# A change to a kernel

A Trainium2 kernel in Tile. Each change is traced through the code before it is run; then its result is given, and at the end why.

## The inputs

From the reference program:

~~~python
D_MODEL = 1024
BATCH = 1
SEQ = 512
DEPTH = 1
NSA_HEADS = 16
NSA_KV_GROUPS = 2
NSA_HEADS_PER_GROUP = NSA_HEADS // NSA_KV_GROUPS
NSA_HEAD_DIM = 64
CMP_BLOCK = 32
CMP_STRIDE = 16
CMP_HIDDEN = 256
SLC_BLOCK = 64
SLC_TOPN = 16
WINDOW = 512
Q_BLOCK = 128
ROPE_THETA = 500000.0
ROPE_DIM = NSA_HEAD_DIM // 4
FORCED_SCORE = 1.0e4
RET_HEADS = 8
RET_KEY_DIM = 64
RET_VAL_DIM = 128
RET_CHUNK = 128
RET_ROPE_THETA = 10000.0
D_FF = 2816
EPS = 1e-6
GN_EPS = 1e-5
NEG_INF = -1e30
NSA_Q_W = NSA_HEADS * NSA_HEAD_DIM
NSA_KV_W = NSA_KV_GROUPS * NSA_HEAD_DIM
NSA_GATE_W = 3 * NSA_HEADS
RET_QK_W = RET_HEADS * RET_KEY_DIM
RET_V_W = RET_HEADS * RET_VAL_DIM
IN_WIDTHS = (NSA_Q_W, NSA_KV_W, NSA_KV_W, NSA_KV_W, NSA_KV_W, NSA_KV_W, NSA_KV_W,
             NSA_GATE_W, RET_QK_W, RET_QK_W, RET_V_W, RET_V_W, 2 * D_MODEL)
D_IN = sum(IN_WIDTHS)
CHUNK = 64
SB_HEADS = 8
SB_HEAD_DIM = 64
SB_WIDTH = SB_HEADS * SB_HEAD_DIM
DA_HEADS = 4
DA_HEAD_DIM = 64
N_SUB = 3
NEG = -1e30
def setup_inputs(seed=0):
    out = dict(first_inputs(seed))
    for name, value in second_inputs(seed + 1).items():
        if name != "x":
            out[name + "_2"] = value
    return out
def setup_inputs(seed=0):
    import zlib
    import numpy as np
    out = dict(_drawn_inputs(seed))
    spreads = {}
    factors = {'ffn1_norm': 5.087,
     'mix_norm': 3.817,
     'cmp_pos_emb': 15.469,
     'ret_gn_gain': 22.806,
     'ffn2_norm': 19.424,
     'final_norm': 7.937,
     'b_ada_2': 3.785,
     'da_lambda_q1_2': 64.0,
     'da_lambda_k1_2': 64.0,
     'da_subln_2': 19.064,
     'norm_pre_2': 4.032,
     'norm_post_2': 4.082,
     'da_lambda_q2_2': 8.0,
     'da_lambda_k2_2': 7.623}
    for name, (base, spread) in spreads.items():
        noise = np.random.default_rng([zlib.crc32(name.encode()), seed]).standard_normal(out[name].shape)
        drawn = base * np.exp(spread * noise) if base else spread * noise
        out[name] = __import__('jax').numpy.asarray(drawn.astype(out[name].dtype))
    for name, factor in factors.items():
        out[name] = (out[name] * factor).astype(out[name].dtype)
    return out
~~~

## The kernel

This version passes the check below. Parts that the changes do not touch are left out, as marked.

~~~python
import math
from contextlib import ExitStack
from itertools import chain, islice
import numpy as np
import concourse.bass as bass
import concourse.tile as tile
from concourse import mybir
F32 = mybir.dt.float32
F32R = mybir.dt.float32r
AF = mybir.ActivationFunctionType
ALU = mybir.AluOpType
AX = mybir.AxisListType.X
P = 128
S = 512
D = 1024
KD = D // P
NT = S // P
FT = 22
CHUNKS = ((0, 8), (8, 8), (16, 6))
NEG = -1e30
# ... lines 21 to 26 stand in the diff
GATES = (0, 2, 1, 2, 1, 3, 1, 4)
BANKS = {"mm": 2, "S": 2, "T": 2, "o": 2}
LAMBDA_INIT = 0.8 - 0.6 * math.exp(0.0)
VC = {}
_n = 0
for _name, _w in (("ffn1_norm", 8), ("mix_norm", 8), ("gn", 8), ("ffn2_norm", 8), ("final_norm", 8),
                  ("c", 8), ("b_ada", 72), ("npre", 24), ("npost", 24), ("subln", 1),
                  ("lam", 4), ("pos", 16)):
    VC[_name] = _n
    _n += _w
NVEC = _n
SWAP8 = [i + 8 if i < 8 else i - 8 if i < 16 else i for i in range(32)]
SWAP16 = [(i + 16) % 32 for i in range(32)]
def drain(gen):
    for _ in gen:
        pass
def then(gen, f, *args):
    yield from gen
    f(*args)
    yield
class Emit:
    def __init__(self, ctx, tc, ins, out, dbg=None, stop=None):
        self.ctx, self.tc, self.nc, self.a, self.out = ctx, tc, tc.nc, ins, out
        self.dbg, self.stop = dbg or {}, stop
        e = ctx.enter_context
        self.const = e(tc.tile_pool(name="const", bufs=1))
        self.w = e(tc.tile_pool(name="w", bufs=1))
        self.hp = e(tc.tile_pool(name="hp", bufs=1))
        self.dram = e(tc.tile_pool(name="dram", bufs=1, space=bass.MemoryType.DRAM))
        self.psum = e(tc.tile_pool(name="psum", bufs=1, space=bass.MemoryType.PSUM))
    def sbuf(self, name):
        return self.tc.tile_pool(name=name, bufs=1)
    def bank(self, tag="mm", shape=(P, S), name="ps"):
        return self.psum.tile(list(shape), F32, tag=tag, name=name, bufs=BANKS[tag])
    def dump(self, name, t):
# ... lines 62 to 67 left out
    def constants(self):
# ... lines 69 to 74 left out
        self.eps, self.gneps, self.one = c[:, 0:1], c[:, 1:2], c[:, 2:3]
# ... lines 76 to 86 left out
        self.cols = self.const.tile([P, 7, KD], F32, tag="cols", name="cols")
    def v(self, name, i=0, n=1):
        return self.vec[:, VC[name] + i:VC[name] + i + n]
    def split(self, hi, lo, src):
        self.nc.scalar.copy(hi, src)
        self.nc.vector.tensor_sub(lo, src, hi.bitcast(F32))
    def slab(self, src, n=D, keep=None):
        raw = self.w.tile([P, D], F32, tag="wr", name="wr", bufs=4)
        self.nc.sync.dma_start(raw[:, :n], src.rearrange("p k c -> p (k c)") if len(src.shape) == 3 else src)
        if keep is None:
            hi = self.w.tile([P, D], F32R, tag="wh", name="wh", bufs=3)[:, :n]
            lo = self.w.tile([P, D], F32R, tag="wl", name="wl", bufs=3)[:, :n]
        else:
            hi, lo = keep
        self.split(hi, lo, raw[:, :n])
        return hi, lo
    def mm3(self, ps, wl, hs, cols=FULL, m=P, kmajor=False, out0=0):
        n, (c0, c1) = len(hs), cols
        passes = ((0, 0), (1, 0), (0, 1))
        seq = [(a, b, i) for i in range(n) for a, b in passes] if kmajor else \
            [(a, b, i) for a, b in passes for i in range(n)]
        for k, (a, b, i) in enumerate(seq):
            self.nc.tensor.matmul(ps[:m, c0 - out0:c1 - out0], wl[a][:, i * m:(i + 1) * m], hs[i][b][:, c0:c1],
                                  start=k == 0, stop=k == 3 * n - 1)
    def block_units(self, src, hs, box, n=D, m=P):
        ps, w = self.bank("mm"), self.slab(src, n)
        k = 0
        for a, b in ((0, 0), (1, 0), (0, 1)):
            for i in range(KD):
                self.nc.tensor.matmul(ps[:m], w[a][:, i * m:(i + 1) * m], hs[i][b], start=k == 0, stop=k == 23)
                k += 1
                if k % UNIT == 0 and k < 24:
                    yield
        box.append(ps)
    def block(self, src, hs, tag="mm"):
# ... lines 122 to 133 stand in the diff
        first = key not in accs
        if first:
            accs[key] = self.nrm.tile([P, 256], F32, tag="sqa", name="sqa", bufs=2)[:, :n]
        sq = accs[key] if first else self.nrm.tile([P, 256], F32, tag="sq", name="sq", bufs=2)[:, :n]
        self.nc.scalar.activation(sq, src, AF.Square, scale=scale)
        if not first:
            self.nc.vector.tensor_add(accs[key], accs[key], sq)
    def mean(self, accs, key):
        a = accs[key]
        ps = self.bank("o", name="ms")[:, :a.shape[-1]]
        self.nc.tensor.matmul(ps, self.ones_d, a, start=True, stop=True)
        return ps
# ... lines 146 to 153 stand in the diff
        r = pool.tile([P, S], F32, tag="gr", name="gr", bufs=1)
        nc.scalar.activation(r, src, AF.Square)
        yield
        ps = self.bank("o", name="ms")
        nc.tensor.matmul(ps, self.ones_p, r, start=True, stop=True)
        nc.scalar.activation(r, ps, AF.Ln, bias=eps)
        nc.scalar.activation(r, r, AF.Exp, scale=-0.5)
        return r
    def new_h(self):
        return [(self.hp.tile([P, S], F32R, tag="h", name="hh", bufs=16),
                 self.hp.tile([P, S], F32R, tag="h", name="hl", bufs=16)) for _ in range(KD)]
    def put_h(self, h, c, src, col, r, shift=None):
        nc = self.nc
        t = self.nrm.tile([P, 256], F32, tag="nt", name="nt", bufs=2)[:, :c[1] - c[0]]
        nc.vector.scalar_tensor_tensor(t, src, col, r, op0=ALU.mult, op1=ALU.mult)
        hi, lo = h[0][:, c[0]:c[1]], h[1][:, c[0]:c[1]]
        if shift is None:
            self.split(hi, lo, t)
# ... lines 172 to 178 stand in the diff
            s = pool.tile([P, S], F32, tag="silu", name="silu", bufs=2)
            nc.scalar.activation(s, pg, AF.Silu)
            nc.vector.tensor_mul(s, s, pu)
            hl = (pool.tile([P, S], F32R, tag="act", name="ah", bufs=18),
                  pool.tile([P, S], F32R, tag="act", name="al", bufs=18))
            self.split(*hl, s)
            acts[f] = hl
# ... lines 186 to 201 stand in the diff
                if filler:
                    filler(pool, f)
            hl = [acts[f] for f in range(f0, f0 + nf)]
            n = nf * P
            if c < len(CHUNKS) - 1:
                for ob in range(KD):
                    ps = self.bank("mm" if ob % 2 else "S")
                    self.mm3(ps, self.slab(a[wd][ob][:, f0:f0 + nf, :], n), hl, kmajor=True)
                    down(ob, ps, FULL, c)
            else:
                ws = []
                for ob in range(KD):
# ... lines 214 to 222 stand in the diff
                take(ob, ps, cols)
            finish(cols)
    def tiles(self, pool, tag, n=KD):
        return [pool.tile([P, S], F32, tag=tag, name=tag, bufs=n) for _ in range(n)]
    def next_norm1(self, xs, gname, after=None):
        h, accs = self.new_h(), {}
        def take(ob, ps, cols):
            x = xs[ob][:, cols[0]:cols[1]]
            self.nc.vector.scalar_tensor_tensor(x, ps, 0.5, x, op0=ALU.mult, op1=ALU.add)
            self.acc(accs, cols, x)
        def finish(cols):
            r = self.root(self.mean(accs, cols))
            for d in range(KD):
                x = xs[d][:, cols[0]:cols[1]]
                self.put_h(h[d], cols, x, self.v(gname, d), r)
                if after:
                    after(d, cols)
        return h, take, finish
    def next_final(self, xs):
        nc = self.nc
        h, accs = self.new_h(), {}
        def take(ob, ps, cols):
            x = xs[ob][:, cols[0]:cols[1]]
            nc.vector.scalar_tensor_tensor(x, ps, 0.5, x, op0=ALU.mult, op1=ALU.add)
            self.acc(accs, (cols, 0), x)
            self.acc(accs, (cols, 1), x, self.v("final_norm", ob))
        def finish(cols):
            n = cols[1] - cols[0]
            r1 = self.root(self.mean(accs, (cols, 0)))
            m2 = self.mean(accs, (cols, 1))
            t = self.nrm.tile([P, 256], F32, tag="nt", name="nt", bufs=2)[:, :n]
            nc.vector.tensor_mul(t, m2, r1)
            nc.vector.tensor_mul(t, t, r1)
            r2 = self.root(t)
            nc.vector.tensor_mul(r2, r2, r1)
            for d in range(KD):
                self.put_h(h[d], cols, xs[d][:, cols[0]:cols[1]], self.cols[:, 6, d:d + 1], r2,
                           self.shift[:, 0, d:d + 1])
            for d in range(KD):
                x = xs[d][:, cols[0]:cols[1]]
                nc.vector.scalar_tensor_tensor(x, x, self.v("final_norm", d), r1, op0=ALU.mult, op1=ALU.mult)
        return h, take, finish
    def next_post(self, xs, ys, i, nxt, evac, out=None):
        nc = self.nc
        h, accs = (None if nxt is None else self.new_h()), {}
        def take(ob, ps, cols):
            y = ys[ob][:, cols[0]:cols[1]]
            evac(y, ps)
            self.acc(accs, (cols, 0), y)
        def finish(cols):
            r = self.root(self.mean(accs, (cols, 0)))
            for d in range(KD):
                x, y = xs[d][:, cols[0]:cols[1]], ys[d][:, cols[0]:cols[1]]
                nc.vector.scalar_tensor_tensor(y, y, self.post[:, i, d:d + 1], r, op0=ALU.mult, op1=ALU.mult)
                nc.vector.tensor_add(x, x, y)
                if nxt is None:
# ... lines 279 to 281 left out
            if nxt is None:
                return
            r = self.root(self.mean(accs, (cols, 1)))
            for d in range(KD):
                self.put_h(h[d], cols, xs[d][:, cols[0]:cols[1]], self.pre[:, nxt, d:d + 1], r,
                           self.shift[:, nxt, d:d + 1])
        return h, take, finish
    def vnat_units(self, src, hs, box):
        banks = [self.bank("mm", (P, 2, 256), "pv") for _ in range(2)]
        w = [self.slab(src[kh]) for kh in range(2)]
        for i in range(NT):
            n = 0
            for a, b in ((0, 0), (0, 1), (1, 0)):
                for k in range(KD):
                    self.nc.tensor.matmul(banks[i // 2][:, i % 2, :], hs[k][a][:, i * P:(i + 1) * P],
# ... lines 297 to 301 left out
        box.append(banks)
    def vsplit(self, pool, banks, tag, bufs):
        hi = pool.tile([P, NT, 256], F32R, tag=tag, name=tag + "h", bufs=bufs)
        lo = pool.tile([P, NT, 256], F32R, tag=tag, name=tag + "l", bufs=bufs)
        for b in range(2):
            self.split(hi[:, 2 * b:2 * b + 2, :], lo[:, 2 * b:2 * b + 2, :], banks[b])
        return hi, lo
    def vpairs(self, pool, banks, tag):
        t = pool.tile([P, NT, 4, 2, 64], F32R, tag=tag, name=tag, bufs=1)
        for b in range(2):
            v = t[:, 2 * b:2 * b + 2]
            self.split(v[:, :, :, 0], v[:, :, :, 1], banks[b].rearrange("p i (g c) -> p i g c", c=64))
# ... lines 314 to 323 left out
    def stack_k(self, pool, src, tag, bufs, heads=(0, 1)):
# ... lines 325 to 342 left out
    def evac(self, pool, ps, scale=1.0, tag="ev", bufs=2):
        t = pool.tile([P, S], F32, tag=tag, name=tag, bufs=bufs)
        self.nc.scalar.mul(t, ps, scale)
        return t
    def tri(self, pool, tag, bufs, dt=F32):
        a = pool.tile([P, 1280], dt, tag=tag, name=tag, bufs=bufs)
        return [a[:, OFFQ[i]:OFFQ[i] + P * (i + 1)] for i in range(NT)]
    def tri_t(self, pool, tag, bufs, dt=F32R):
        a = pool.tile([P, 1280], dt, tag=tag, name=tag, bufs=bufs)
        return [a[:, OFFK[j]:OFFK[j] + S - P * j] for j in range(NT)], a
    def transposes(self, pool, pv, js, tag):
# ... lines 354 to 357 left out
        for j in js:
            n = S - j * P
            ps = self.bank("T", name="pT")
# ... lines 361 to 370 left out
    def pv_block(self, o, vhl, col, m, pt, j, first=True, last=True):
        for k, (a, b) in enumerate(((0, 0), (0, 1), (1, 0))):
            self.nc.tensor.matmul(o[:m, j * P:S], vhl[a][:, j, col:col + m], pt[b],
                                  start=first and j + k == 0, stop=last and j + k == NT + 1)
    def pv_pairs(self, o, v, g, pt, j, first=True, last=True):
        for k in range(2):
            self.nc.tensor.matmul(o[:, j * P:S], v[:, j, g].rearrange("p a c -> p (a c)"), pt[k],
                                  start=first and j + k == 0, stop=last and j + k == NT)
# ... lines 379 to 382 left out
    def softmax_block(self, pool, i, q, kh, kl, mask, den, pv):
        nc = self.nc
        n = P * (i + 1)
        ps = self.bank("S", name="pS")
# ... lines 387 to 389 left out
        nc.vector.tensor_tensor_reduce(out=pv[i], in0=ps[:, :n], in1=mask[:, 384 - P * i:512],
                                       op0=ALU.add, op1=ALU.min, scale=-1.0, scalar=3e38, accum_out=mx)
        nc.scalar.activation(pv[i], pv[i], AF.Exp, bias=mx, scale=-1.0, accum_out=den[:, i:i + 1])
    def scores_t(self, j, k, q, bank="S"):
        n = S - j * P
        ps = self.bank(bank, name="pS")
# ... lines 396 to 399 left out
    def compress(self, pool, src, w1, box):
# ... lines 401 to 416 left out
        ps = self.bank("o", name="pc")
# ... lines 418 to 423 left out
                                     w[b][:, t * 256:(t + 1) * 256], start=k == 0, stop=k == 47)
                    k += 1
            yield
        hid = pool.tile([64, 256], F32, tag="hid", name="hid", bufs=1)
        th = pool.tile([64, 256], F32, tag="th", name="th", bufs=1)
        nc.scalar.copy(hid, ps[:64, :256])
        nc.vector.tensor_mul(th, hid, hid)
        nc.vector.tensor_scalar(th, th, 0.044715, 1.0, op0=ALU.mult, op1=ALU.add)
        nc.vector.tensor_mul(th, th, hid)
        nc.scalar.activation(th, th, AF.Tanh, scale=math.sqrt(2.0 / math.pi))
        nc.vector.scalar_tensor_tensor(hid, th, 1.0, hid, op0=ALU.add, op1=ALU.mult)
        yield
        yield
        pt = self.bank("T", name="pT")
        for i in range(2):
            nc.tensor.transpose(pt[:, i * 64:(i + 1) * 64], hid[:, i * P:(i + 1) * P], self.ident[:64, :64])
        box.append(pt)
    def nsa_consts(self, pool):
        nc, a = self.nc, self.a
        N = self.N = {}
        for nm, shape in (("rope_c", [S]), ("rope_s", [S]), ("mask", [S]), ("cmask", [2, NT, 32])):
            N[nm] = pool.tile([P] + shape, F32, tag=nm, name=nm)
            nc.sync.dma_start(N[nm], a[nm])
        for nm in ("kch", "kcl"):
            N[nm] = pool.tile([P, 2, 96], F32R, tag=nm, name=nm)
            nc.vector.memset(N[nm].bitcast(F32), 0.0)
        N["vc"] = pool.tile([P, 4, 2, 64], F32R, tag="vc", name="vc")
        N["gs"] = pool.tile([P, NT, 48], F32, tag="gs", name="gs")
    def nsa_kv(self, pool, ip, hs):
        nc, a, N = self.nc, self.a, self.N
        rcs = ip.tile([P, 2, 64], F32, tag="rcs", name="rcs")
        nc.sync.dma_start(rcs, a["rope_cmp"])
        self.pos2 = ip.tile([P, 2, 16], F32, tag="pos2", name="pos2")
        nc.sync.dma_start(self.pos2, a["pos2"])
        w2 = ip.tile([P, 2, P], F32, tag="w2", name="w2", bufs=1)
# ... lines 459 to 465 stand in the diff
        for nm, b in (("slc", 2), ("win", 3)):
            t = self.evac(ip, self.block(a["w_kv"][b], hs), bufs=3)
            N[nm] = pool.tile([P, S], F32, tag="kraw", name="kraw", bufs=2)
            self.rope(ip, t, N["rope_c"], N["rope_s"], SWAP8, N[nm])
        yield from ck
        pk = box.pop()
        cv = self.compress(ip, vc_t, "cmp_v_w1", box)
        next(cv)
        ht = ip.tile([P, 2, 64], F32, tag="ht", name="ht", bufs=1)
        nc.scalar.mul(ht, pk[:, :P].rearrange("p (k n) -> p k n", k=2), 0.5)
        yield
        ps = self.bank("o", name="pc")
        for i in range(2):
            nc.tensor.matmul(ps[:, :64], w2[:, i, :], ht[:, i, :], start=i == 0, stop=i == 1)
        kc0 = ip.tile([P, 64], F32, tag="kc0", name="kc0", bufs=1)
        nc.scalar.copy(kc0, ps[:, :64])
        self.rope(ip, kc0, rcs[:, 0, :], rcs[:, 1, :], SWAP8, kc0)
        self.split(N["kch"][:, :, 32:64], N["kcl"][:, :, 32:64], kc0.rearrange("p (g n) -> p g n", g=2))
        yield from cv
        pt = box.pop()
        hv = ip.tile([P, 2, 2, 2, 2, 2, 32], F32, tag="hv", name="hv", bufs=1)
        nc.gpsimd.memset(hv, 0.0)
        ptv = pt[:, :P].rearrange("p (k g n) -> p k g n", k=2, g=2)
        for e in range(2):
            for r in range(2):
                nc.scalar.mul(hv[:, :, :, e, r, e, :], ptv, 0.5)
        yield
        ps = self.bank("o", name="pc")
        for g in range(2):
            for e in range(2):
                o = ps[:, (2 * g + e) * 64:(2 * g + e + 1) * 64]
                for i in range(2):
                    nc.tensor.matmul(o, hv[:, i, g, e].rearrange("p r h n -> p (r h n)"), w2v[:, i, :],
                                     start=i == 0, stop=i == 1, skip_group_check=True)
        self.split(N["vc"][:, :, 0], N["vc"][:, :, 1], ps[:, :256].rearrange("p (g c) -> p g c", c=64))
    def nsa_gates(self, ip, hs):
# ... lines 502 to 504 left out
        gt = ip.tile([48, S], F32, tag="gat", name="gat", bufs=1)
        nc.scalar.activation(gt, box.pop()[:48], AF.Tanh, scale=0.5)
        yield
        pt = self.bank("T", name="pT")
# ... lines 509 to 517 left out
    def nsa_q(self, pool, hs, p):
        N, box = self.N, []
        yield from self.block_units(self.a["w_q"][p], hs, box)
        q0 = self.evac(pool, box.pop(), 0.125)
# ... lines 522 to 524 left out
    def nsa_cmp(self, pool, p):
# ... lines 526 to 528 left out
        ps = self.bank("S", name="pS")
# ... lines 530 to 538 left out
        pt = self.bank("T", name="pT")
# ... lines 540 to 548 left out
        nc.scalar.activation(pc, pc, AF.Exp)
# ... lines 550 to 553 left out
        nc.vector.reciprocal(st[:, 1], st[:, 1])
# ... lines 555 to 558 left out
        pt = self.bank("T", name="pT")
# ... lines 560 to 566 left out
    def nsa_scores(self, pool, h, box):
# ... lines 568 to 570 left out
        for br, nm in enumerate(("slc", "win")):
# ... lines 572 to 578 left out
            nc.vector.reciprocal(den, den)
# ... lines 580 to 584 left out
    def nsa_values(self, pool, h, pvs, ao):
        N = self.N
# ... lines 587 to 589 left out
        o = self.bank("o", name="po")
        self.nc.tensor.matmul(o, N["vc"][:, 2 * g + e].rearrange("p a c -> p (a c)"), N["pct"],
                              start=True, stop=False)
        for br, js in ((0, (2, 3)), (1, (0, 1)), (1, (2, 3)), (None, None)):
# ... lines 594 to 596 left out
            if br is not None:
# ... lines 598 to 600 left out
    def nsa_stream(self, pool, base, put):
        N = self.N
# ... lines 603 to 627 left out
    def ret_proj(self, pool, hs, t):
# ... lines 629 to 635 left out
        q0 = self.evac(pool, box.pop())
# ... lines 637 to 640 left out
        k0 = self.evac(pool, box.pop())
# ... lines 642 to 645 left out
        banks = box.pop()
        vf = pool.tile([P, NT, 2, P], F32, tag="vf", name="vf", bufs=1)
        st = pool.tile([P, NT, 2], F32, tag="rst", name="rst", bufs=2)
        for b in range(2):
            nc.scalar.copy(vf[:, 2 * b:2 * b + 2].rearrange("p i e c -> p i (e c)"), banks[b])
# ... lines 651 to 659 left out
    def ret_gate(self, pool, hs, h):
# ... lines 661 to 664 left out
        nc.scalar.activation(tg, pg, AF.Tanh, scale=0.5)
# ... lines 666 to 668 left out
    def ret_head(self, pool, h, put):
# ... lines 670 to 672 left out
        for j in range(NT):
            hl = self.pt_tile(pool, "rp", 2, S - j * P)
            self.split(*hl, self.scores_t(j, k, q))
            for part in hl:
                d = part[:, 0:P]
                nc.gpsimd.tensor_mul(d, d.bitcast(F32), self.causal)
            if j == 0:
                o = self.bank("o", name="po")
# ... lines 681 to 683 left out
            prev = hl
# ... lines 685 to 694 left out
    def gate(self, pool, dst, wg, ob, hs, bufs=2):
        box = []
        yield from self.block_units(self.a[wg][ob], hs, box)
        t = pool.tile([P, S], F32, tag="gt", name="gt", bufs=bufs)
        self.nc.scalar.activation(t, box.pop(), AF.Tanh, scale=0.5)
        self.nc.sync.dma_start(dst[ob], t)
        yield
    def merge(self, pool, name, na, nb, src_a, src_b, wa, wb, ga, gb, fused=False):
        nc, a = self.nc, self.a
        mids = []
        n_in = 2 * (na + nb)
        def sp(ip, n, src):
            out = []
            for i in range(n):
                t = src(ip, i)
                hl = (ip.tile([P, S], F32R, tag="in", name="inh", bufs=n_in),
                      ip.tile([P, S], F32R, tag="in", name="inl", bufs=n_in))
                self.split(*hl, t)
                out.append(hl)
            return out
        with self.sbuf(name + "i") as ip:
            def gated(w, hl, g, ob, bank):
                t = ip.tile([P, S], F32, tag="mt", name="mt", bufs=3)
                nc.sync.dma_start(t, g[ob])
                ps = self.bank(bank)
                self.mm3(ps, w, hl, kmajor=True)
                nc.vector.scalar_tensor_tensor(t, t, 1.0, ps, op0=ALU.add, op1=ALU.mult)
                return t
            ah, bh = sp(ip, na, src_a), sp(ip, nb, src_b)
            for ob in range(KD):
                w1 = self.slab(a[wa][ob])
                if fused:
                    n = na * P
                    w1, w2 = (w1[0][:, :n], w1[1][:, :n]), (w1[0][:, n:], w1[1][:, n:])
                ta = gated(w1, ah, ga, ob, "mm")
                if not fused:
                    w2 = self.slab(a[wb][ob])
                tb = gated(w2, bh, gb, ob, "S")
                nc.vector.tensor_add(ta, ta, tb)
                hl = (pool.tile([P, S], F32R, tag="mid", name="midh", bufs=2 * KD),
                      pool.tile([P, S], F32R, tag="mid", name="midl", bufs=2 * KD))
# ... lines 736 to 742 stand in the diff
                keep = None
# ... lines 744 to 750 stand in the diff
        def put_a(p, t):
            nc.sync.dma_start(da[p], t)
        def put_r(h, t):
            nc.sync.dma_start(dr[h], t)
        with self.sbuf("mx1") as pool:
            gates = chain.from_iterable(self.gate(pool, d, w, ob, hs) for ob in range(KD)
                                        for d, w in ((ga, "w_gma"), (gr, "w_gmr")))
            self.causal = pool.tile([P, P], F32, tag="causal", name="causal")
            nc.sync.dma_start(self.causal, a["causal"])
            self.nsa_consts(pool)
            with self.sbuf("mx1i") as ip:
                fill = chain(self.nsa_v(pool, hs), self.nsa_gates(ip, hs), self.nsa_q(pool, hs, 0))
                for _ in self.nsa_kv(pool, ip, hs):
                    next(fill, None)
                drain(fill)
            with self.sbuf("mx1w") as wp:
                att = self.nsa_stream(wp, pool, put_a)
                for p in range(8):
                    q = self.nsa_q(pool, hs, p + 1) if p < 7 else ()
                    own = islice(gates, 4 * GATES[p])
                    if p % 2 == 0:
                        fill, ret = chain(q, self.ret_proj(pool, hs, p // 2), own), iter(())
                    else:
                        fill = chain(self.ret_gate(pool, hs, p - 1), q, self.ret_gate(pool, hs, p), own)
                        ret = chain(self.ret_head(pool, p - 1, put_r), self.ret_head(pool, p, put_r))
                    for s in range(24):
                        next(att)
                        next(fill, None)
                        if s % 3:
                            next(ret, None)
                    drain(fill)
                    drain(ret)
                for _ in att:
                    next(gates, None)
                drain(gates)
        return da, dr, ga, gr
    def ada(self, pool, n):
# ... lines 788 to 796 left out
        for b in range(2):
            ps = self.bank("S", (P, NT, P), "pa")
# ... lines 799 to 803 left out
    def ada_cols(self):
        nc = self.nc
        m = self.mod.rearrange("p (i k d) -> p i k d", i=3, k=3)
        self.pre, self.post = self.cols[:, 0:3], self.cols[:, 3:6]
        nc.vector.scalar_tensor_tensor(self.pre, m[:, :, 1], 1.0,
# ... lines 809 to 813 left out
        nc.vector.tensor_mul(self.cols[:, 6], self.pre[:, 0], self.v("final_norm", 0, 8))
        self.shift = m[:, :, 0]
    def stick_consts(self, pool):
        nc = self.nc
        N = self.N = {}
# ... lines 819 to 826 left out
    def sb_qk(self, pool, hs, t, pre=None):
        a, N, box = self.a, self.N, []
        if pre:
            box.append(pre[0])
        else:
            yield from self.block_units(a["w_qa_2"][t], hs, box)
        qq = self.stack_q(pool, self.evac(pool, box.pop(), 0.125), "sq", 4)
        yield
        if pre:
            box.append(pre[1])
        else:
            yield from self.block_units(a["w_ka_2"][t], hs, box)
        kk = self.stack_k(pool, self.evac(pool, box.pop()), "sk", 4)
# ... lines 840 to 850 left out
    def sb_scores(self, pool, h):
# ... lines 852 to 860 left out
        nc.scalar.activation(sp, sp, AF.Exp)
        nc.scalar.activation(sp, sp, AF.Ln, bias=self.one)
# ... lines 863 to 870 left out
    def sb_sums(self, pool, h):
        nc, N = self.nc, self.N
        zt, z, sph, spl = N["z", h]
        for b in range(NT):
            n = S - b * P
            ps = self.bank("T", name="pS")
            k, last = 0, 2 * (NT - b) - 1
            for j in range(b, NT):
                for part in (sph, spl):
                    nc.tensor.matmul(ps[:, (j - b) * P:n], N["tri"] if j == b else N["one"], part[j],
                                     start=k == 0, stop=k == last)
# ... lines 882 to 886 left out
        nc.scalar.activation(z, z, AF.Exp)
        (wh, h1), (wl, l1) = self.tri_t(pool, "swh", 1), self.tri_t(pool, "swl", 1)
        self.split(h1, l1, z)
        N["w", h] = wh, wl
        yield
    def sb_values(self, h, ya):
        wh, wl = self.N["w", h]
        o = self.bank("o", name="po")
        for j in range(NT):
            self.pv_pairs(o, self.N["sv", h // 4], h % 4, (wh[j], wl[j]), j)
# ... lines 897 to 916 left out
    def diff_consts(self, pool):
# ... lines 918 to 921 left out
        ps = self.bank("o", name="pl")
        nc.tensor.matmul(ps[:, :2], self.ones, lm[:, 0:2], start=True, stop=True)
        nc.scalar.activation(lm[:, 0:2], ps[:, :2], AF.Exp)
# ... lines 925 to 927 left out
    def da_qk(self, pool, hs, t):
        a, N, box = self.a, self.N, []
        yield from self.block_units(a["w_qd_2"][t], hs, box)
        qq = self.stack_q(pool, self.evac(pool, box.pop(), 0.125), "dq", 2)
        yield
        yield from self.block_units(a["w_kd_2"][t], hs, box)
        kk = self.stack_k(pool, self.evac(pool, box.pop()), "dk", 4)
        N["da", t] = qq, kk
        yield
    def da_head(self, pool, t, put):
        nc, lm, N = self.nc, self.lm, self.N
        bias = pool.tile([P, S], F32, tag="bias", name="bias", bufs=1)
        nc.sync.dma_start(bias, self.a["da_bias"][t])
# ... lines 941 to 943 left out
        for c in range(2):
            pvs.append(self.tri(pool, "p", 2))
            for i in range(NT):
                self.softmax_block(pool, i, qq[c], *kk[c], bias, den[:, c], pvs[c])
                if i % 2:
                    yield
        nc.vector.reciprocal(den, den)
        nc.vector.tensor_scalar(den[:, 1], den[:, 1], lm[:, 2:3], None, op0=ALU.mult)
        for i in range(NT):
            nc.vector.tensor_scalar(pvs[0][i], pvs[0][i], den[:, 0, i:i + 1], None, op0=ALU.mult)
            nc.vector.scalar_tensor_tensor(pvs[0][i], pvs[1][i], den[:, 1, i:i + 1], pvs[0][i],
                                           op0=ALU.mult, op1=ALU.add)
        yield
        pt = self.transposes(pool, pvs[0], (0, 1), "pt")
        yield
        o = self.bank("o", name="po")
        v, m = N["dv", t // 2], (t % 2) * P
        for j in pt:
            self.pv_block(o, v, m, P, pt[j], j)
        pt = self.transposes(pool, pvs[0], (2, 3), "pt")
        yield
        for j in pt:
            self.pv_block(o, v, m, P, pt[j], j)
        of = pool.tile([P, S], F32, tag="of", name="of", bufs=1)
        nc.scalar.copy(of, o)
        yield
        r = yield from self.root_of(pool, of, self.eps)
        nc.vector.scalar_tensor_tensor(of, of, lm[:, 3:4], r, op0=ALU.mult, op1=ALU.mult)
        put(t, of)
        yield
    def mixer2(self, hs):
        nc, a = self.nc, self.a
        da, dr = (self.dram.tile([4, P, S], F32, tag="y" + n, name="y" + n) for n in "ad")
        ga, gd = (self.dram.tile([KD, P, S], F32, tag="e" + n, name="e" + n) for n in "ad")
        with self.sbuf("mx2") as pool:
            self.stick_consts(pool)
# ... lines 980 to 986 stand in the diff
            def dv(t):
                return self.v_group(pool, hs, a["w_vd_2"][t], ("dv", t))
            def sq(t):
                return self.sb_qk(pool, hs, t)
            def dq(t):
                return self.da_qk(pool, hs, t)
            def g(n):
                return islice(gates, 4 * n)
            plan = [(dq(0), sv(0)), (sq(1), dv(0)), (dq(1), g(2)), (sq(2), g(2)), (dq(2), g(1)),
                    (sq(3), sv(1), dv(1)), (dq(3), g(1)), (g(4),), (g(4),), (g(2),)]
            sb = self.sb_stream(pool, lambda t, y: nc.sync.dma_start(da[t], y))
            dd = iter(())
            for r in range(10):
                units = [8, 8, 8, 8, 8, 8, 8, 8, 8, 8][r]
                fill = chain(*plan[r])
                if r % 2 == 1 and r < 9:
                    drain(dd)
                    dd = self.da_head(pool, r // 2, lambda t, y: nc.sync.dma_start(dr[t], y))
                for s in range(7):
                    next(sb)
                    next(fill, None)
                    if s in (1, 2, 4, 6, 5):
                        next(dd, None)
                    next(fill, None)
                    if s < 2 or r == 5:
                        next(fill, None)
                drain(fill)
            drain(sb)
            drain(dd)
            drain(gates)
        return da, dr, ga, gd
    def reload(self, d):
        def src(ip, i):
            t = ip.tile([P, S], F32, tag="back", name="back", bufs=2)
            self.nc.sync.dma_start(t, d[i])
            return t
        return src
    def emit_out(self, ts):
        for i in range(KD):
            self.nc.sync.dma_start(self.out[i], ts[i])
    def run(self):
        nc, a = self.nc, self.a
        with self.sbuf("x1") as xp:
            self.nrm = xp
            xs = self.tiles(xp, "x")
            for c in HALVES:
                for i in range(KD):
                    nc.sync.dma_start(xs[i][:, c[0]:c[1]], a["x"][i][:, c[0]:c[1]])
            self.constants()
            h0, accs = self.new_h(), {}
            for c in HALVES:
                for d in range(KD):
                    self.acc(accs, c, xs[d][:, c[0]:c[1]])
                r = self.root(self.mean(accs, c))
                for d in range(KD):
                    self.put_h(h0[d], c, xs[d][:, c[0]:c[1]], self.v("ffn1_norm", d), r)
            dx = self.dram.tile([KD, P, S], F32, tag="dx", name="dx")
            def spill(d, c):
                nc.sync.dma_start(dx[d][:, c[0]:c[1]], xs[d][:, c[0]:c[1]])
# ... lines 1046 to 1052 stand in the diff
            for i in range(KD):
                nc.sync.dma_start(xs[i], dx[i])
            with self.sbuf("n1") as self.nrm:
                with self.sbuf("m1") as pool:
# ... lines 1057 to 1063 stand in the diff
                            self.ada(pool, f // 2)
                        if f == 18:
                            self.ada_cols()
# ... lines 1067 to 1075 stand in the diff
                    mids = self.merge(pool, "m2", 4, 4, self.reload(da), self.reload(dr),
# ... lines 1077 to 1091 stand in the diff
        def down(ob, ps, cols, c):
            if c == 0:
                nc.scalar.copy(ys[ob], ps)
            elif cols == FULL:
                nc.vector.tensor_add(ys[ob], ys[ob], ps)
            else:
# ... lines 1098 to 1104 stand in the diff
    if cols is not None:
        w = w[:, cols]
    k, n = w.shape
    return np.ascontiguousarray(w.reshape(k // P, P, n // P, P).transpose(2, 1, 0, 3))
def pack_nat(w):
    w = np.asarray(w)
    n = w.shape[1] // 256
    return np.ascontiguousarray(
        w.reshape(2, 4, P, n, 256).transpose(3, 0, 2, 1, 4).reshape(n, 2, P, 1024))
def cols(v):
    return np.asarray(v).reshape(-1, P).T
def pad_col(v):
    v = np.asarray(v).reshape(-1)
    out = np.zeros((P, 1), v.dtype)
    out[:v.size, 0] = v
    return out
def rope_tables(pos, rot, theta):
    half = rot // 2
    fr = np.float32(theta) ** (-(np.arange(half, dtype=np.float32) * np.float32(2.0) / np.float32(rot)))
    ang = (np.asarray(pos, np.float32)[:, None] * fr[None, :].astype(np.float32)).astype(np.float32)
    return np.cos(ang.astype(np.float64)), np.sin(ang.astype(np.float64))
def shape_constants():
    out = {}
    out["ident"] = np.eye(P, dtype=np.float32)
    def nsa(pos):
        c, s = rope_tables(pos, 16, 500000.0)
        ct = np.ones((64, len(pos)))
        st = np.zeros((64, len(pos)))
        ct[0:8], ct[8:16] = c.T, c.T
        st[0:8], st[8:16] = -s.T, s.T
        return np.tile(ct, (2, 1)).astype(np.float32), np.tile(st, (2, 1)).astype(np.float32)
    out["rope_c"], out["rope_s"] = nsa(np.arange(S))
    c, s = nsa(np.tile(np.arange(32) * 16 + 31, 2))
    out["rope_cmp"] = np.stack([c, s], 1)
    kk = np.arange(S) - 384
# ... lines 1140 to 1154 left out
    ct, st = c[:, f].T, np.where(d < 32, -1.0, 1.0)[:, None] * s[:, f].T
# ... lines 1156 to 1166 left out
def layout(i):
    g = {k: np.asarray(v) for k, v in i.items()}
    out = shape_constants()
    out["x"] = np.ascontiguousarray(g["x"][0].T.reshape(KD, P, S))
# ... lines 1171 to 1177 left out
    for k in (1, 2):
        for n in ("gate", "up", "down"):
            out[f"ffn{k}_w_{n}"] = pack(g[f"ffn{k}_w_{n}"][0])
# ... lines 1181 to 1184 left out
    out["w_kv"] = pack(np.concatenate([kc, vc, ks, kw], 1))
# ... lines 1186 to 1201 left out
    out["w_out"] = pack(g["w_out"][0])
    out["w_ada"] = np.ascontiguousarray(g["w_ada_2"][0].reshape(KD, P, 9, D).transpose(2, 0, 1, 3))
    for k in (1, 2):
        for n in ("gate", "up", "down"):
            out[f"ffn{k}_w_{n}_2"] = pack(g[f"ffn{k}_w_{n}_2"][0])
# ... lines 1207 to 1209 left out
    out["w_qa_2"], out["w_ka_2"], out["w_va_2"] = pack(qa), pack(ka), pack_nat(va)
# ... lines 1211 to 1213 left out
    out["w_out_2"] = pack(g["w_out_2"][0])
    return out
def kernel(**inputs):
# ... lines 1217 to 1227 left out
    return np.ascontiguousarray(got.reshape(D, S).T)[None]
~~~

## The check

Each version is built for the chip and then run in the instruction-level simulator with its race detector on. The run must end, and the outputs must be finite and agree with the reference within bounds. A version can fail by a data race, a semaphore race, a deadlock, NaN or inf, wrong values, a read of memory that it has not written, or a refusal by the build. The simulator fills memory that was never written with NaN and refuses most reads of bytes that still belong to an earlier tile. Tile gives a tile its slot at its first write; tiles of one tag take their slots in the order in which the code first writes them, while other ready work may be reordered; a deadlock over slots is found when the kernel is built.

## Change 1, to the kernel above

~~~diff
--- before.py
+++ after.py
@@ -21,6 +21,9 @@
 BIG = 1e30
 FULL = (0, S)
 HALVES = ((0, 256), (256, 512))
+THIRDS = ((0, 256), (256, 384), (384, 512))
+CUTS = {"x": HALVES, "mx1": HALVES, "f2": HALVES, "fb1": HALVES, "mx2": THIRDS, "fb2": THIRDS, "end": THIRDS}
+SPLIT = {"x": 1, "f2": 3, "fb1": 3, "fb2": 3}
 OFFQ = (0, 128, 384, 768)
 OFFK = (0, 512, 896, 1152)
 UNIT = 6
@@ -122,12 +125,12 @@
         ps = self.bank(tag)
         self.mm3(ps, self.slab(src), hs)
         return ps
-    def blocks_by_halves(self, srcs, hs, keep=None):
+    def blocks_by_pieces(self, srcs, hs, cuts, keep=None):
         w = [self.slab(s, keep=keep[i] if keep and i < len(keep) else None) for i, s in enumerate(srcs)]
-        banks = [self.bank("mm" if i < 2 else "S") for i in range(len(srcs))]
-        for c in HALVES:
+        banks = [self.bank(("mm", "S", "T")[i // 2]) for i in range(len(srcs))]
+        for c in cuts:
             for ps, wl in zip(banks, w):
-                self.mm3(ps, wl, hs, cols=c)
+                self.mm3(ps, wl, hs, cols=c, kmajor=True)
         return banks
     def acc(self, accs, key, src, scale=1.0):
         n = src.shape[-1]
@@ -146,8 +149,8 @@
     def root(self, ps, eps=None):
         n = ps.shape[-1]
         r = self.nrm.tile([P, 256], F32, tag="rstd", name="rstd", bufs=3)[:, :n]
-        self.nc.scalar.activation(r, ps, AF.Ln, bias=self.eps if eps is None else eps)
-        self.nc.scalar.activation(r, r, AF.Exp, scale=-0.5)
+        self.nc.scalar.activation(r, ps, AF.Sqrt, bias=self.eps if eps is None else eps)
+        self.nc.vector.reciprocal(r, r)
         return r
     def root_of(self, pool, src, eps):
         nc = self.nc
@@ -172,7 +175,7 @@
         else:
             nc.scalar.activation(hi, t, AF.Identity, bias=shift)
             nc.vector.scalar_tensor_tensor(lo, t, shift, hi.bitcast(F32), op0=ALU.add, op1=ALU.subtract)
-    def ffn(self, pool, hs, wg, wu, wd, down, finish, filler=None, nsplit=1):
+    def ffn(self, pool, hs, wg, wu, wd, down, finish, first, last, filler=None):
         nc, a = self.nc, self.a
         acts = {}
         def act(f, pg, pu):
@@ -186,16 +189,19 @@
         def kept(n):
             t = pool.tile([P, 3072], F32R, tag="wk", name="wk", bufs=4)
             return [t[:, i * n:(i + 1) * n] for i in range(3072 // n)]
-        done = 0
+        nsplit, done = SPLIT[first], 0
         for c, (f0, nf) in enumerate(CHUNKS):
             if c == 0:
                 keep = None
                 if nsplit > 1:
                     parts = kept(D) + kept(D)
                     keep = [(parts[2 * i], parts[2 * i + 1]) for i in range(3)]
-                banks = self.blocks_by_halves([a[w][f] for f in range(nsplit) for w in (wg, wu)], hs, keep)
+                banks = self.blocks_by_pieces([a[w][f] for f in range(nsplit) for w in (wg, wu)], hs,
+                                              CUTS[first], keep)
                 for f in range(nsplit):
                     act(f, banks[2 * f], banks[2 * f + 1])
+                    if filler:
+                        filler(pool, f)
                 done = nsplit
             for f in range(max(f0, done), f0 + nf):
                 act(f, self.block(a[wg][f], hs), self.block(a[wu][f], hs, "S"))
@@ -214,9 +220,9 @@
                     if ob % 2 == 0:
                         parts = kept(n)
                     ws.append(self.slab(a[wd][ob][:, f0:f0 + nf, :], n, parts[2 * (ob % 2):2 * (ob % 2) + 2]))
-                self.last_products(ws, hl, lambda ob, ps, cols: down(ob, ps, cols, c), finish)
-    def last_products(self, ws, hl, take, finish):
-        for cols in HALVES:
+                self.last_products(ws, hl, lambda ob, ps, cols: down(ob, ps, cols, c), finish, CUTS[last])
+    def last_products(self, ws, hl, take, finish, cuts):
+        for cols in cuts:
             for ob in range(KD):
                 ps = self.bank("mm" if ob % 2 else "S")[:, :cols[1] - cols[0]]
                 self.mm3(ps, ws[ob], hl, cols=cols, kmajor=True, out0=cols[0])
@@ -459,7 +465,8 @@
         nc.sync.dma_start(w2, a["cmp_k_w2"])
         w2v = ip.tile([P, 2, 64], F32, tag="w2v", name="w2v", bufs=1)
         nc.sync.dma_start(w2v, a["cmp_v_w2"])
-        kc_t, vc_t = (self.evac(ip, b, bufs=3) for b in self.blocks_by_halves([a["w_kv"][0], a["w_kv"][1]], hs))
+        kc_t, vc_t = (self.evac(ip, b, bufs=3) for b in self.blocks_by_pieces([a["w_kv"][0], a["w_kv"][1]], hs,
+                                                                            CUTS["mx1"]))
         box = []
         ck = self.compress(ip, kc_t, "cmp_k_w1", box)
         next(ck)
@@ -736,7 +743,7 @@
                 self.split(*hl, ta)
                 mids.append(hl)
         return mids
-    def out_products(self, name, wout, mids, take, finish):
+    def out_products(self, name, wout, mids, take, finish, last):
         with self.sbuf(name) as pool:
             ws = []
             for ob in range(KD):
@@ -744,7 +751,7 @@
                 if ob < KD - 1:
                     keep = [pool.tile([P, D], F32R, tag="wo", name="wo", bufs=2 * KD - 2) for _ in range(2)]
                 ws.append(self.slab(self.a[wout][ob], keep=keep))
-            self.last_products(ws, mids, take, finish)
+            self.last_products(ws, mids, take, finish, CUTS[last])
     def mixer1(self, hs):
         nc, a = self.nc, self.a
         da, dr, ga, gr = (self.dram.tile([KD, P, S], F32, tag="d" + n, name="d" + n) for n in ("a", "r", "ga", "gr"))
@@ -980,7 +987,7 @@
             self.diff_consts(pool)
             gates = chain.from_iterable(self.gate(pool, d, w, ob, hs, 1) for ob in range(KD)
                                         for d, w in ((ga, "w_ga_2"), (gd, "w_gd_2")))
-            pre = self.blocks_by_halves([a["w_qa_2"][0], a["w_ka_2"][0]], hs)
+            pre = self.blocks_by_pieces([a["w_qa_2"][0], a["w_ka_2"][0]], hs, CUTS["mx2"])
             drain(self.sb_qk(pool, hs, 0, pre))
             def sv(t):
                 return self.v_group(pool, hs, a["w_va_2"][t], ("sv", t))
@@ -1046,7 +1053,7 @@
             h1, take, finish = self.next_norm1(xs, "mix_norm", spill)
             with self.sbuf("f1") as pool:
                 self.ffn(pool, h0, "ffn1_w_gate", "ffn1_w_up", "ffn1_w_down",
-                         lambda ob, ps, cols, c: self.down1(xs, take, ob, ps, cols, c), finish)
+                         lambda ob, ps, cols, c: self.down1(xs, take, ob, ps, cols, c), finish, "x", "mx1")
         da, dr, ga, gr = self.mixer1(h1)
         with self.sbuf("x2") as xp:
             xs = self.tiles(xp, "x")
@@ -1057,7 +1064,7 @@
                     mids = self.merge(pool, "m1", 8, 8, self.reload(da), self.reload(dr),
                                       "w_branch_nsa", "w_branch_ret", ga, gr)
                     h2, take, finish = self.next_norm1(xs, "ffn2_norm")
-                    self.out_products("m1o", "w_out", mids, take, finish)
+                    self.out_products("m1o", "w_out", mids, take, finish, "f2")
                 with self.sbuf("f2") as pool:
                     def filler(pool, f):
                         if f % 2 == 1 and f < 18:
@@ -1067,9 +1074,10 @@
                     self.shift = self.mod.rearrange("p (i k d) -> p i k d", i=3, k=3)[:, :, 0]
                     h3, take3, finish3 = self.next_final(xs)
                     self.ffn(pool, h2, "ffn2_w_gate", "ffn2_w_up", "ffn2_w_down",
-                             lambda ob, ps, cols, c: self.down1(xs, take3, ob, ps, cols, c), finish3, filler)
+                             lambda ob, ps, cols, c: self.down1(xs, take3, ob, ps, cols, c), finish3,
+                             "f2", "fb1", filler)
                 with self.sbuf("y1") as yp:
-                    h4 = self.ffn_ada(yp, xs, h3, 0, 1, 1)
+                    h4 = self.ffn_ada(yp, xs, h3, 0, 1, 1, "fb1", "mx2")
             da, dr, ga, gr = self.mixer2(h4)
             with self.sbuf("n2") as self.nrm:
                 with self.sbuf("m2") as pool:
@@ -1077,15 +1085,15 @@
                                       "w_br_2", None, ga, gr, fused=True)
                     ys = self.tiles(pool, "y")
                     h5, take, finish = self.next_post(xs, ys, 1, 2, lambda y, ps: nc.scalar.mul(y, ps, 0.5))
-                    self.out_products("m2o", "w_out_2", mids, take, finish)
+                    self.out_products("m2o", "w_out_2", mids, take, finish, "fb2")
                 with self.sbuf("y2") as yp:
-                    self.ffn_ada(yp, xs, h5, 2, 2, None)
+                    self.ffn_ada(yp, xs, h5, 2, 2, None, "fb2", "end")
     def down1(self, xs, take, ob, ps, cols, c):
         if cols == FULL:
             self.nc.vector.scalar_tensor_tensor(xs[ob], ps, 0.5, xs[ob], op0=ALU.mult, op1=ALU.add)
         else:
             take(ob, ps, cols)
-    def ffn_ada(self, yp, xs, hs, i, k, nxt):
+    def ffn_ada(self, yp, xs, hs, i, k, nxt, first, last):
         nc = self.nc
         ys = self.tiles(yp, "y")
         h, take, finish = self.next_post(xs, ys, i, nxt, lambda y, ps: nc.vector.tensor_add(y, y, ps), self.out)
@@ -1098,7 +1106,7 @@
                 take(ob, ps, cols)
         with self.sbuf(f"fb{k}") as pool:
             self.ffn(pool, hs, f"ffn{k}_w_gate_2", f"ffn{k}_w_up_2", f"ffn{k}_w_down_2", down, finish,
-                     nsplit=2 if i else 1)
+                     first, last)
         return h
 def pack(w, cols=None):
     w = np.asarray(w)
~~~

### Trace

1. The hunks, in order.
 - Constants: `THIRDS`, `CUTS` and `SPLIT` are added.
 - `blocks_by_halves` becomes `blocks_by_pieces`: bank tag by `("mm", "S", "T")[i // 2]`, pieces from `cuts`, `kmajor=True`.
 - `root`: Ln and Exp become a ScalarE Sqrt and a VectorE `reciprocal` on tile `rstd`.
 - `ffn` signature: `first, last, filler=None`, and `nsplit` goes.
 - `ffn` body: `nsplit` from `SPLIT[first]`, cuts from `CUTS[first]`, filler also called for the split blocks.
 - `last_products` takes `cuts`.
 - `nsa_kv`: two sources with `CUTS["mx1"]`.
 - `out_products` takes `last`.
 - `mixer2`: `pre` with `CUTS["mx2"]`.
 - `run` and `ffn_ada`: the new arguments.

2. Names and arguments. `SPLIT[first]` is read with "x", "f2", "fb1" and "fb2", all present. `CUTS` is read with those four and with "mx1", "mx2" and "end", all present. The f2 call passes `finish3, "f2", "fb1", filler`, which matches `down, finish, first, last, filler`. `ffn_ada(yp, xs, h3, 0, 1, 1, "fb1", "mx2")` and `ffn_ada(yp, xs, h5, 2, 2, None, "fb2", "end")` match `i, k, nxt, first, last`. Both calls of `last_products` carry cuts, and both calls of `out_products` carry a key. No printed call has the old form.

3. Banks in the split. With `nsplit` 3 there are six sources: i = 0, 1 take "mm", 2, 3 take "S", 4, 5 take "T". `BANKS` gives two of each, so every tile has its own slot. With two sources (x, `nsa_kv`, `mixer2`) both are "mm", as before. Together with "o" the tags make 2+2+2+2 = 8 banks, the PSUM capacity. Could a seventh tile be needed before one is freed? `act(f, banks[2 * f], banks[2 * f + 1])` drains them in order f = 0, 1, 2, and the six matmul streams ask for no other bank.

4. Slabs in the split. `parts = kept(D) + kept(D)`: `3072 // 1024` is 3, so there are six slices and three (hi, lo) pairs, for i = 0, 1, 2. Sources 3, 4 and 5 take `wh` and `wl`, each `bufs=3`. All six weights must live through every piece, and exactly three of `wh` are wanted. Source 5 takes the third slot, and no fourth is requested before the matmuls are written. `wr` has 4 slots for six raws, but each raw is free after `self.split(hi, lo, raw[:, :n])`, which needs nothing from the matmuls. No cycle is formed.

5. Second use of `wk`. The last chunk has nf = 6, n = 768 and `3072 // 768` = 4, so `kept(n)` is called at ob = 0, 2, 4, 6: four more tiles after the first two, in four slots. Tiles 3 and 4 find free slots. Tiles 5 and 6 wait for the two of chunk 0, whose last readers are the split matmuls, long before. At ob = 0 the slices are parts[0:2], at ob = 1 parts[2:4]. In SBUF, `wk` with `bufs=4` already had its size in each ffn pool, because the last chunk makes four such tiles. f2 and fb1 add no new tag, so there is no growth.

6. Accumulation groups. One trip for THIRDS: c = (0, 256) on banks 0 to 5, then (256, 384), then (384, 512). Each `mm3` runs 24 matmuls with `start=k == 0` and `stop=k == 3 * n - 1`. Does the start at (256, 384) harm columns 0 to 255? The Trainium skill's PSUM page says that the first matmul clears `has_written` bits over the 2 KiB bank and not its data, and that a second open group in the bank would be damaged. Here the first group has had its 24th matmul before the next starts in that bank, and groups between them go to other banks. TensorE matmuls complete in program order. The data of columns 0 to 255 stay.

7. `kmajor=True`. The sequence is (0,0), (1,0), (0,1) for i = 0, then i = 1, up to 7. The same 24 products enter the same sum, and only rounding order alters. `wl[a]` and `hs[i][b]` are indexed as before.

8. `last_products` with THIRDS. For (384, 512), `ps = self.bank(...)[:, :128]`, and `mm3` writes `ps[:m, 384 - 384:512 - 384]` = 0:128 and reads `hs[i][b][:, 384:512]`. Widths agree. Is a 128-wide F32R moving operand new? `pv_block` at j = 3 writes `o[:m, 384:512]` from F32R operands, also 128 wide; and 128 is within the 512 limit. In `take`, `y = ys[ob][:, cols[0]:cols[1]]` is 128 wide, as is `ps`.

9. `acc`, `mean` and `put_h` at width 128. `acc` slices `sqa` and `sq` to `n = src.shape[-1]`; `mean` slices its bank by `a.shape[-1]`; `root` uses `ps.shape[-1]`; `put_h` uses `c[1] - c[0]`. The tiles are 256 wide and no piece exceeds 256. `sqa` has two slots: piece 0 of `next_post` uses keys (cols, 0) and (cols, 1), each last read by its `mean` matmul. Piece 1's first accumulator follows the first of those, so three pieces recycle without a cycle. `next_final` runs with "fb1", which is HALVES.

10. Coverage. THIRDS joins 0 to 256, 256 to 384 and 384 to 512 with no gap, so every column of the new `h` and of `ys` is written before `mixer2` and fb2. The h tag has 16 slots and one generation fills all 16. The new h is first written in `finish`, after all 22 gate and up blocks have read the old one. After m2o, the old h was last read inside `mixer2`. Lines 279 to 281, which deal with the last output, are left out; they lie in code already driven by `cols`.

11. `root`. Sqrt computes sqrt(ps + eps) with `bias=self.eps`, a [P, 1] column, and `nc.vector.reciprocal(r, r)` works in place in SBUF, the same form as `nc.vector.reciprocal(den, den)`. Is the argument ever negative? `mean` sums squares, and in `next_final` `t` is m2 times r1 twice, non-negative; eps is positive, so no zero divisor arises. The Trainium skill's ScalarE page advises exactly VectorE's reciprocal in place of the Rsqrt table, gives Sqrt a loose budget, and measures 58 ULP against 165 for exp. `rstd` has 3 slots; at most `r1` and `r2` live together. Table loads are placed by the compiler where a function needs one, so alternation with Tanh costs only time.

12. Filler. For f2, calls now come at f = 0, 1, 2 in the split and then at 3 to 21. `if f % 2 == 1 and f < 18` runs `ada(pool, 0)` at f = 1 and n = 1 to 8 at 3 to 17; f = 0 and 2 do nothing, and f = 18 runs `ada_cols`. Each n occurs once. At f = 1, `ada` asks for "S" in `ps = self.bank("S", (P, NT, P), "pa")` twice. Are those slots free while banks 4 and 5 are still full? `act(1, banks[2], banks[3])` stands before the filler and is the last reader of both S banks; the remaining pair is in "T". The printed part of `ada` asks only for "S"; lines 788 to 796 are left out and not judged. Had the filler run before `act(1)`, it would wait on a later reader; here that reader comes first. `self.cols[:, 6, ...]` and `self.shift` are read in `finish3`, after f = 18.

13. Weighing. No fault was found. The riskiest new access is the six-bank split with the filler inside it. Slots close by `("mm", "S", "T")[i // 2]` against `BANKS`, three `keep` pairs plus three `wh`, and `act` before `filler`. The new norm closes by positive eps and the in-place reciprocal. What remains is rounding in the new norm and the unseen lines of `ada` and `next_post`. The forecast is that the version passes.

Verdict before the run: it passes the check (chance of passing: 88 in 100).

### Result

The version passed the check.

## Why change 1 passed

A near version read memory that it had not written, or went out of bounds:

~~~text
RuntimeError: Attempt to read data for sbuf tensor mod_112 (id: 20) accessed memory that's uninitialized
~~~

From that version to this one:

~~~diff
--- before.py
+++ after.py
@@ -201,4 +201,6 @@
                 for f in range(nsplit):
                     act(f, banks[2 * f], banks[2 * f + 1])
+                    if filler:
+                        filler(pool, f)
                 done = nsplit
             for f in range(max(f0, done), f0 + nf):
~~~

The easiest break is the adaptive modulation. `filler` in the f2 pool runs `self.ada(pool, f // 2)` only when `if f % 2 == 1 and f < 18`, so the nine calls for n = 0 to 8 fall on f = 1, 3, ..., 17. `SPLIT["f2"]` is now 3, and `done = nsplit` makes the later loop start at f = 3. In the kernel before the change, that call used nsplit 1, so the loop itself reached f = 1.

The change keeps the n = 0 call by writing `if filler:` / `filler(pool, f)` inside the split loop. It stands after `act(f, banks[2 * f], banks[2 * f + 1])`, so at f = 1 the two "S" banks already have their readers when `ada` asks for `self.bank("S", (P, NT, P), "pa")`.

The near version lacks only those two lines. `ada(pool, 0)` was then never called, and the run stopped with a read of `mod_112` that was "uninitialized". The writes in `ada` are not printed. Likely the missing part is the first shift, and the reader is `ada_cols` or `put_h` through `self.shift[:, 0, d:d + 1]`; the message names only the tensor.

The deciding rule comes from the code and the check: each part of `mod` must be written before it is read. The six banks fit because `("mm", "S", "T")[i // 2]` asks for two of each tag, as `BANKS` holds.

On a chip. No chip run of this version is shown, and a pass in the simulator leaves that open.

The trace in hindsight. Step 12 decided it: it counted the filler at f = 1 and n = 1 to 8 at f = 3 to 17, and placed the S drain before the filler. It did not say that missing calls would leave `mod` unwritten.

Step 11 is false in "advises exactly VectorE's reciprocal in place of the Rsqrt table": the ScalarE page names the reciprocal followed by a Sqrt ACTIVATE, while the code takes Sqrt first and the reciprocal second.

The result settles, for the simulator and its bounds, the rounding of the new norm and the unseen lines of `ada` and `next_post`. Step 10 (the last output), step 12 (the body of `ada`) and step 8 (the F32R type of the `pv_block` operands) leaned on left-out lines.

To carry over. When a change moves loop trips into a separate split path, list every side call that the old trips made, such as a filler keyed to the trip index, and check that each index still occurs once before its results are read.
